# A change to a kernel

A Trainium2 kernel in raw Bass. Each change is traced through the code before it is run; then its result is given, and at the end why.

## The inputs

From the reference program:

~~~python
D_MODEL = 1024
BATCH = 1
SEQ = 256
DEPTH = 2
DEC_BATCH = 8
DEC_SEQ = 8
PAST_LEN = 1024
PAGE_SIZE = 128
H_A = 6
H_B = 6
H_C = 4
N_HEADS_TOT = H_A + H_B + H_C
D_HEAD = D_MODEL // N_HEADS_TOT
D_MIX = N_HEADS_TOT * D_HEAD
D_C = D_HEAD // 2
H_IDX = 8
D_IDX = D_HEAD
TOPK_MAX = 256
DIL_CFG = ((128, 1), (512, 4), (2048, 16))
A_WIN = 2048
N_BUCKETS = 32
MAX_DIST = 128
D_FF = 4 * D_MODEL
Q_BLOCK = 128
DN_ALPHA = (2 * DEPTH) ** 0.25
DN_BETA = (8 * DEPTH) ** -0.25
LN_EPS = 1e-5
PROJ_SIZES = (H_A * D_HEAD, H_A * D_HEAD, H_A * D_HEAD,
              H_B * D_HEAD, H_B * D_HEAD, H_B * D_HEAD,
              H_IDX * D_IDX, D_IDX, H_IDX,
              H_C * 2 * D_C, H_C * 2 * D_C, H_C * 2 * D_C)
N_IN = sum(PROJ_SIZES)
kernel_name = 'hybrid_dilated_dsa_diff_decoder'
~~~

The reference program's inputs, by name, type and shape:

~~~text
x_prompt: float32 [1, 256, 1024]
x_sample: float32 [8, 8, 1024]
cache_a_k: float32 [2, 8, 1024, 6, 64]
cache_a_v: float32 [2, 8, 1024, 6, 64]
cache_b_k: float32 [2, 80, 128, 6, 64]
cache_b_v: float32 [2, 80, 128, 6, 64]
cache_b_ik: float32 [2, 80, 128, 64]
cache_c_k: float32 [2, 80, 128, 4, 2, 32]
cache_c_v: float32 [2, 80, 128, 4, 64]
page_table: int32 [8, 8]
c_prompt: float32 [1, 1024]
c_sample: float32 [8, 1024]
rel_bias: float32 [32, 16]
w_ada_mix: float32 [2, 1024, 3072]
b_ada_mix: float32 [2, 3072]
w_in: float32 [2, 1024, 3656]
lam: float32 [2, 4, 32]
subln_g: float32 [2, 64]
w_o: float32 [2, 1024, 1024]
ln1_g: float32 [2, 1024]
ln1_b: float32 [2, 1024]
w_ada_mlp: float32 [2, 1024, 3072]
b_ada_mlp: float32 [2, 3072]
w_up: float32 [2, 1024, 4096]
w_down: float32 [2, 4096, 1024]
ln2_g: float32 [2, 1024]
ln2_b: float32 [2, 1024]
~~~

## The kernel

This version passes the check below. Parts that the changes do not touch are left out, as marked.

~~~python
import math
from contextlib import ExitStack
import numpy as np
import concourse.bass as bass
from concourse import mybir
F32 = mybir.dt.float32
BF16 = mybir.dt.bfloat16
I32 = mybir.dt.int32
ALU = mybir.AluOpType
ACT = mybir.ActivationFunctionType
AX_X = mybir.AxisListType.X
ds = bass.ds
P = 128
D = 1024
KD = D // P
DEPTH = 2
# ... lines 17 to 20 left out
T = TP + TS
# ... lines 22 to 42 left out
NZ = 22
VA, VB, VC = 0, 384, 768
KIWI = DH + HI
ADA_T, V_T, FEAT_T, WO_T, UP_T, DOWN_T = 24, 8, 20, 8, 32, 32
RING = 4
V_AT = ADA_T
FEAT_AT = V_AT + V_T
ADA2_AT = FEAT_AT + FEAT_T
WO_AT = ADA2_AT + ADA_T
UP_AT = WO_AT + WO_T
DOWN_AT = UP_AT + UP_T
TILES = DOWN_AT + DOWN_T
AT = {"mix": 0, "v": V_AT, "feat": FEAT_AT, "mlp": ADA2_AT, "wo": WO_AT, "up": UP_AT, "down": DOWN_AT}
def some(kind, l, first, last):
    return [(kind, l, i) for i in range(first, last)]
def weave(dense, ada):
    out, taken = [], 0
    for n, d in enumerate(dense):
        upto = len(ada) // 2 * (n + 1) // len(dense) * 2
        out += [d, *ada[taken:upto]]
        taken = upto
    return out
INDEXED = [QI + i for i in range(4)]
FEATS = [QA, QA + 1, QA + 2, KA, KA + 1, KA + 2, QC, KC]
LATE = [QC + 1, KC + 1, QB, QB + 1, QB + 2, KB, KB + 1, KB + 2]
MADE = INDEXED + [KI, WI] + FEATS + LATE
# ... lines 69 to 79 stand in the diff
START = [2, 1]
DOTS = [{6: 2, 7: 2, 8: 3, 9: 3, 10: 3, 11: 3}, {5: 2, 6: 2, 7: 2, 8: 2, 9: 2, 10: 3, 11: 3}]
def dots_behind(l, n):
    upto = [sum(c for m, c in DOTS[l].items() if m < x) for x in (n, n + 1)]
    return range(*upto)
FIRST = [t for q in (0, 2, 1, 3) for t in some("mix", 0, 4 * q, 4 * q + 4)]
INDEX = [[("feat", l, m) for m in INDEXED] for l in range(DEPTH)]
PROJ = [proj_tiles(l) for l in range(DEPTH)]
MID = [[("feat", l, m) for m in LATE] for l in range(DEPTH)]
HOMED = (3, 4, 5)
RINGED = [[t for i, t in enumerate(MID[l]) if i not in HOMED] for l in range(DEPTH)]
# ... lines 91 to 98 stand in the diff
G = 32
RC = 2 * G
A_W = NPG * HA * DH
ROW = 1024
K_AT, CK_AT, CV_AT, V_AT_ = 0, NPG * 384, NPG * 512, NPG * 640
SLOT = NPG * ROW
CHECKED = "every page number was checked where the indexer's keys of the first layer were loaded"
UNITS = 2 * NB
ITEMS = 16
PAGES = NPG * 16
PAIRS = NB // 2
HALF = PAST // 2
WIDTH = HALF + NT
P_ADA, P_LN, P_SUB, P_NLAM, P_COEF = 0, 48, 80, 81, 82
NPAR = 83
AT_O = [0, 1, 2, 4, 5, 6, 3, 7]
class Signal:
    def __init__(self, sem, per, depth=0, each=1):
        self.sem, self.per, self.each, self.spare = sem, per, each, depth * each
# ... lines 118 to 133 left out
def program(nc, a, out):
    ctx = ExitStack()
    with ctx:
        def sb(name, shape, dt=F32):
            return ctx.enter_context(nc.sbuf_tensor(name, shape, dt))
        def sem(name):
            return ctx.enter_context(nc.semaphore(name))
# ... lines 141 to 143 left out
        zT = sb("zT", [P, NZ, T])
# ... lines 145 to 148 left out
        ring = sb("ring", [P, RING, KD, P])
# ... lines 150 to 152 left out
        big = sb("big", [P, 2 * SLOT])
        kv = big[:, :].rearrange("p (s w) -> p s w", s=2)
# ... lines 155 to 157 left out
        uT = big[:, 0:FF // P * T].rearrange("p (m t) -> p m t", t=T)
        adarow = sb("adarow", [P, 512])
        PTi = adarow
        onehot = big[0:34, 0:NDIST]
        distb = big[0:H, 2048:2048 + NDIST]
        qs = sb("qs", [P, 2, P])
        qi = sb("qi", [P, PAIRS, 2, HI * NT])
        wall = sb("wall", [P, PAIRS, TS])
        rnew = sb("rnew", [P, PAIRS * NT])
        S = sb("S", [P, 2, L])
        znew = sb("znew", [P, 2 * (TS - NT) + NT])
        ptbuf = sb("ptbuf", [P, 9 * P])
        PT = ptbuf[:, :].rearrange("p (j r) -> p j r", j=9)
        osb = sb("osb", [P, P])
        workbuf = sb("workbuf", [P, 2 * WIDTH])
        work, scores = workbuf[:, 0:WIDTH], workbuf[:, WIDTH:2 * WIDTH]
        low, high = slice(0, TS), slice(TS, P)
        ahead = [x.rearrange("p (k m) -> p k m", k=KD)
                 for m in range(6) for x in (big[:, KD * P * (4 + m):KD * P * (5 + m)],
# ... lines 177 to 182 stand in the diff
        late_home = {i: x.rearrange("p (k m) -> p k m", k=KD) for i, x in zip(HOMED, (
            wkibuf[:, 0:KD * P], zT[:, QI:QI + 4, :].rearrange("p z t -> p (z t)")[:, 0:KD * P],
            oT[:, 4:8, :].rearrange("p k t -> p (k t)")[:, 0:KD * P]))}
        ik = [x[:, 0:PAST].rearrange("p (j w) -> p j w", j=NPG)
              for x in (*(big[:, FF // P * T + PAST * s:FF // P * T + PAST * s + PAST] for s in range(6)),
                        workbuf, ptbuf)]
        sel = sb("sel", [P, WIDTH], BF16)
        ranks = sb("ranks", [P, TOPK_S])
        bound = sb("bound", [P, 2])
        psc = sb("psc", [P, 384])
        psel = sb("psel", [P, 384], BF16)
        adaT = sb("adaT", [P, 2 * DEPTH, 24, NCOND])
        par_all = sb("par_all", [P, DEPTH, NPAR])
        gain = sb("gain", [P, KD, NCOND])
        shift = sb("shift", [P, KD, NCOND])
        sq = sb("sq", [P, 2, T])
        rstd = sb("rstd", [P, T])
        tmp = sq[:, 0, :]
# ... lines 201 to 223 left out
        mx = sb("mx", [P, 2, 4])
        nmx = sb("nmx", [P, 2, 4])
        sm = sb("sm", [P, 2, 4])
        rs = sb("rs", [P, 2, 4])
        mxi, nmxi, smi, rsi = (sb(f"{n}i", [P, 4]) for n in ("mx", "nmx", "sm", "rs"))
        psel_at = [TP, 0]
        dist_s = nc.dram_tensor("dist_sample", [H, REP, NDIST], F32, kind="Internal").ap()
        psf = ctx.enter_context(nc.psum_tensor("psf", [P, 8 * 512], F32))
        bank = [psf[:, 512 * i:512 * i + 512] for i in range(8)]
        passed = sem("passed")
        ld_cond = sem("ld_cond")
        ld_begin = sem("ld_begin")
        ld_first = sem("ld_first")
        ld_x = sem("ld_x")
        ld_const = sem("ld_const")
        ld_w = [sem(f"ld_w{s}") for s in range(RING)]
        ld_ahead = [sem(f"ld_ahead{m}") for m in range(6)]
# ... lines 241 to 246 stand in the diff
        ld_v = [sem(f"ld_v{s}") for s in range(2)]
        ld_ck = [sem(f"ld_ck{s}") for s in range(2)]
        ld_cv = [sem(f"ld_cv{s}") for s in range(2)]
        ld_dist = sem("ld_dist")
        st_dist = sem("st_dist")
        st_a = sem("st_a")
        st_state = sem("st_state")
        st_y = sem("st_y")
        zeroed = sem("zeroed")
        dist_ps = sem("dist_ps")
        dist_sb = sem("dist_sb")
        sig_exp = sem("sig_exp")
        silu_done = sem("silu_done")
        lam_sum = sem("lam_sum")
        lam_exp = sem("lam_exp")
        tile_used = sem("tile_used")
        ada_row = sem("ada_row")
        ada_tp = sem("ada_tp")
        ada_set = sem("ada_set")
# ... lines 266 to 339 left out
        def used(t):
            return PLACE[t] + 1
# ... lines 342 to 351 left out
        def gn_bank(c):
            return bank[(4, 2)[c]]
        def v_bank(g, tt):
            return (0, 1, 5, 6)[2 * g + tt]
        def up_bank(m):
            return bank[(5, 6, 0, 1)[m] if m < 4 else 6 + m % 2]
        def wo_bank(m):
            return bank[(5, 6, 0, 1)[m % 4]]
        def less_bank(k):
            return bank[k]
        def mean_bank(j):
            return bank[(2, 0)[j]]
        def square_bank(j):
            return bank[(7, 1)[j]]
        def ada_group(t):
            kind, l, i = t
            q = i // 4
            if kind == "mix" and l == 0 and q in (1, 2):
# ... lines 370 to 377 stand in the diff
        @block.sync
# ... lines 379 to 389 stand in the diff
                kind, l, i = FIRST[RING + m]
                sp.dma_start(ahead[m].rearrange("p k m -> p (k m)"), a["tiles"][l * TILES + AT[kind] + i]
                             ).then_inc(ld_ahead[m // 2], 16)
            def copy_cache(l, n):
                b, p0 = n // 4, 32 * (n % 4)
                sp.dma_start(out["cache_a"][l * NB + b, p0:p0 + 32, :],
                             a["cache_a"][l * NB + b, p0:p0 + 32, :]).then_inc(st_a, 16)
            def pages(b, why=None):
                sp.sem_inc(passed, 1)
                _, at = nc.values_load_multi_w_load_instructions(ptab[0:1, ds(b * NPG, NPG)], [mybir.EngineType.SP],
                                                                 min_val=0, max_val=N_PHYS - 1,
                                                                 skip_runtime_bounds_check_because=why)
                return at
            def load_pages(l, at, pool, w0, dst, signal, which=range(NPG)):
                for j in which:
                    sp.dma_start(dst[:, j, :], pool[ds(at[j] + l * N_PHYS, 1), :, w0:w0 + dst.shape[2]]
                                 .rearrange("o p w -> (o p) w")).then_inc(signal, 16)
            def load_ik(l, b):
# ... lines 408 to 420 left out
            def load_bias(n):
# ... lines 422 to 426 left out
                elif n < HA + HB + 2 * HC:
# ... lines 428 to 438 left out
            for t in FIRST[:RING]:
# ... lines 440 to 447 left out
            for l in range(DEPTH):
# ... lines 449 to 456 left out
                for n, t in enumerate(PROJ[l]):
# ... lines 458 to 464 left out
                    if t[0] == "mix" or t[0] == "mlp":
# ... lines 466 to 483 left out
                for t in RINGED[l][:RING - 1]:
                    load(t)
                def load_late(i):
                    sp.dma_start(late_home[i].rearrange("p k m -> p (k m)"),
                                 a["tiles"][l * TILES + AT["feat"] + LATE[i]]).then_inc(ld_late[i], 16)
# ... lines 489 to 503 left out
                load_keys(UNIT[2], at)
                for u in UNIT[:-2]:
                    then, after = UNIT[u.n + 2], UNIT[u.n + 3] if u.n + 3 < UNITS else None
                    at, was = pages(after.b, CHECKED) if after else None, at
                    if after:
                        sp.wait_ge(u_s.sem, u_s.done(l, u.n + 1))
                        load_keys(after, at)
                    if u.n + RING - 1 < len(RINGED[l]):
                        load(RINGED[l][u.n + RING - 1])
                    sp.wait_ge(u_o.sem, u_o.done(l, u.n))
                    if then.second:
                        load_b(l, then, was, 1)
                    else:
                        load_a(l, then, 1, 0, 1)
                    load_c(l, then, was, 1, range(NPG // 2 if then.second else NPG))
                for t in MIXOUT[l][:RING]:
                    load(t)
                sp.wait_ge(u_o.sem, u_o.done(l, UNITS - 1))
# ... lines 522 to 529 stand in the diff
                    if t[0] == "up" or t[0] == "down":
                        if d == 8:
                            sp.wait_ge(up_ps.sem, up_ps.done(l, 3))
                        if l + 1 < DEPTH and 8 <= d < 56 and d % 6 == 2:
                            load_ik(l + 1, d // 6 - 1)
                        if d % 2 == 1:
                            copy_cache(l, d // 2 - 2)
                        if d == 28:
                            sp.wait_ge(v_set.sem, v_set.done(l, 7))
                            sp.dma_start(out["vs"][l], vs[0:TS, :]).then_inc(st_state, 16)
                        if d == 30:
                            sp.dma_start(out["vp"][l], vp[:]).then_inc(st_state, 16)
# ... lines 542 to 547 stand in the diff
                            m = d // 2 - 24
                            sp.dma_start(index[m].rearrange("p k m -> p (k m)"),
                                         a["tiles"][(l + 1) * TILES + FEAT_AT + INDEXED[m]]).then_inc(ld_index[m], 16)
                        d += 1
                for t in GAP2[l]:
                    load(t)
                for n in range(4 * NB - 2, 4 * NB):
                    copy_cache(l, n)
            for k in range(1, KD, 2):
                if k < 6:
                    sp.wait_ge(ln_x.sem, ln_x.done(DEPTH - 1, KD + k))
                else:
                    sp.wait_ge(ln_y, 2)
                sp.dma_start(out["y"][:, k - 1:k + 1, :], xT[:, k - 1:k + 1, :]).then_inc(st_y, 16)
            sp.wait_ge(st_y, KD // 2 * 16)
            sp.wait_ge(st_a, DEPTH * 4 * NB * 16)
            sp.wait_ge(st_state, 48 * DEPTH)
        @block.gpsimd
        def _(pool):
# ... lines 567 to 589 left out
            for l in range(DEPTH):
# ... lines 591 to 596 left out
                for half in range(2):
                    q = slice(64 * half, 64 * half + 64)
                    for s in range(2):
                        tokens = zT[q, QI:QI + 4, TP:T].rearrange("p c (i s t) -> p s i c t", s=2, t=NT)
# ... lines 601 to 604 left out
                for u in UNIT:
# ... lines 606 to 608 left out
                    for half in range(2):
                        q = slice(64 * half, 64 * half + 64)
                        first = qs[q, u.s, NT * half:NT * half + NT]
                        pool.tensor_copy(bass.AP(first.tensor, first.offset, [list(first.ap[0]), [G, 3], [1, NT]]),
                                         zT[q, u.q:u.q + 3, t0:t0 + NT])
                        pool.drain()
                    for g in range(4):
                        q = slice(32 * g, 32 * g + 32)
                        pool.tensor_copy(qs[q, u.s, 3 * G + NT * g:3 * G + NT * g + NT], zT[q, u.qc, t0:t0 + NT])
# ... lines 618 to 623 left out
        def _(act):
# ... lines 625 to 632 left out
            def ada_out(t):
                n = ada_group(t)
                act.wait_ge(tile_used, used(t))
                if n:
                    act.wait_ge(ada_tp, n)
                act.activation(adarow[:], bank[3], ACT.Copy).then_inc(ada_row, 1)
            for g in range(4):
                ada_out(FIRST[4 * g + 3])
# ... lines 641 to 663 left out
            for l in range(DEPTH):
                if l:
                    act.wait_ge(st_state, 48 * l)
                def feature(m, ps):
                    if l and m in INDEXED:
                        act.wait_ge(index_ps, 4 * l - 4 + INDEXED.index(m) + 1)
                    elif m in LATE and LATE.index(m) in HOMED:
                        act.wait_ge(late_ps.sem, late_ps.done(l, HOMED.index(LATE.index(m))))
                    else:
                        act.wait_ge(tile_used, used(("feat", l, m)))
                    act.activation(zT[:, m, :], ps[:, 0:T], ACT.Copy, scale=zscale[:, m:m + 1]).then_inc(z_set.sem, 1)
# ... lines 675 to 677 left out
                for e in range(2):
                    ins = act.activation(zT[DH * e:DH * e + DH, KI, :], bank[0][0:DH, 0:T], ACT.Copy)
                ins.then_inc(z_set.sem, 1)
                act.activation(zT[0:HI, WI, :], bank[0][DH:KIWI, 0:T], ACT.Copy, scale=float(HI) ** -0.5
# ... lines 682 to 712 left out
                for t in PROJ[l]:
                    kind, _, i = t
                    if kind == "mix" or kind == "mlp":
                        if i % 4 == 3:
                            ada_out(t)
                        continue
                    if kind == "feat":
# ... lines 720 to 723 left out
                    if kind == "v" and i == V_T - 2:
                        exp_unit(UNIT[0])
                    if kind == "v" and i % 4 == 3:
                        g = i // 4
                        act.wait_ge(tile_used, used(t))
# ... lines 729 to 791 left out
                def squares(j, k):
                    act.wait_ge(res_set.sem, res_set.done(l, KD * j + k))
                    act.wait_ge(ln_acc.sem, ln_acc.free(l, (KD - 1) * j + k) if k < KD - 1
                                else ln_acc.done(l, (KD - 1) * j + k - 2))
                    act.activation(sq[:, k % 2, :], xT[:, k, :], ACT.Square).then_inc(ln_sq.sem, 1)
                def norm(j):
                    act.wait_ge(ln_m.sem, ln_m.done(l, j))
                    act.activation(rstd[:], mean_bank(j)[:, 0:T], ACT.Square).then_inc(ln_msq.sem, 1)
                    if j == 1 and l + 1 == DEPTH:
                        act.activation(hT[:, 0, :], mean_bank(j)[:, 0:T], ACT.Copy, scale=-1.0).then_inc(ln_mean, 1)
                    act.wait_ge(ln_var.sem, ln_var.done(l, j))
                    act.activation(rstd[:], rstd[:], ACT.Sqrt, bias=epsc[:]).then_inc(ln_std.sem, 1)
                    if j == 0 and GAP[l]:
                        ada_out(GAP[l][3])
                    if j == 1 and GAP2[l]:
                        ada_out(GAP2[l][3])
                    if j == 0 or l + 1 < DEPTH:
                        for k in range(KD):
# ... lines 810 to 815 stand in the diff
                            act.wait_ge(h_sample.sem, h_sample.done(l + j, KD * (1 - j) + k))
                        else:
                            act.wait_ge(ln_n.sem, ln_n.done(l, KD * j + k))
                        g = P_LN + 2 * KD * j + k
                        act.activation(xT[:, k, :], xT[:, k, :], ACT.Identity, scale=par_all[:, l, g:g + 1],
                                       bias=par_all[:, l, g + KD:g + KD + 1]).then_inc(ln_x.sem, 1)
                for k in range(KD):
                    squares(0, k)
                norm(0)
                for t in MLP[l]:
                    kind, _, m = t
                    if kind == "up":
                        if m < 4:
                            act.wait_ge(up_ps.sem, up_ps.done(l, m))
                        else:
                            act.wait_ge(tile_used, used(t))
                        act.wait_ge(up_set.sem, up_set.free(l, m))
                        act.activation(sq[:, m % 2, :], up_bank(m)[:, 0:T], ACT.Relu).then_inc(up_relu.sem, 1)
                    elif kind == "down":
                        if m % 4 == 3:
                            squares(1, m // 4)
                    elif m % 4 == 3:
                        ada_out(t)
                norm(1)
        @block.tensor
        def _(pe):
            for signal in (u_s, u_tp, u_o, i_tp, i_o, sc_ps):
                pe.sem_inc(signal.sem, signal.spare)
            def slot_of(t):
                r = ring_at(t)
                pe.wait_ge(ld_w[r % RING], 16 * (r // RING) + 16)
                return r % RING
            def wide(tile, kk):
                return tile.rearrange("p (e b) m -> p e (b m)", e=2)[:, kk, :]
            def h_wait(l, j, k):
                pe.wait_ge(h_prompt.sem, h_prompt.done(l, KD * j + k))
                pe.wait_ge(h_sample.sem, h_sample.done(l, KD * j + k))
            def chunk(t, ps, rhs):
                s = slot_of(t)
                for k in range(KD):
                    ins = pe.matmul(ps[:, 0:T], ring[:, s, k, :], rhs[:, k, :], start=k == 0, stop=k == KD - 1)
                ins.then_inc(tile_used, 1)
            def ada_tile(t):
                n, i = ada_group(t), t[2] % 4
                if i == 0 and n:
                    pe.wait_ge(ada_row, n)
                if t in FIRST[RING:]:
# ... lines 863 to 868 stand in the diff
                    c = 2 * i + kk
                    g = c % 4
                    ins = pe.matmul(bank[3][G * g:G * g + G, :], cz[:, c, :], wide(tile, kk), start=c < 4, stop=c >= 4)
                ins.then_inc(tile_used, 1)
                return n if i == 3 else None
            def ada_turn(n):
                pe.wait_ge(ada_row, n + 1)
                if n:
                    pe.wait_ge(ada_set, n)
                for q in range(4):
                    ins = pe.transpose(bank[4][:, P * q:P * q + P], adarow[:, P * q:P * q + P], ident[:])
                ins.then_inc(ada_tp, 1)
            def sums(l, j):
                pe.wait_ge(ln_acc.sem, ln_acc.done(l, (KD - 1) * (j + 1) - 1))
                pe.matmul(mean_bank(j)[:, 0:T], onesd[:], acc[:, 0, :], start=True, stop=False)
                pe.matmul(square_bank(j)[:, 0:T], onesd[:], acc[:, 1, :], start=True, stop=False)
                pe.wait_ge(res_set.sem, res_set.done(l, KD * j + KD - 1))
                pe.matmul(mean_bank(j)[:, 0:T], onesd[:], xT[:, KD - 1, :], start=False, stop=True).then_inc(ln_m.sem, 1)
# ... lines 887 to 897 left out
            for n, t in enumerate(FIRST):
                ada_tile(t)
                if n == 4:
                    pe.wait_ge(ld_begin, N_BEGIN)
                    ada_turn(0)
                if n in (7, 11):
                    ada_turn(n // 4)
                if n == 7:
                    for m, q in enumerate(INDEX[0]):
                        part_of_queries(m, q, range(KD // 2))
                if n == 11:
                    pe.wait_ge(ld_first, N_FIRST)
                    for c, (u0, u1) in enumerate(DIST):
                        pe.matmul(dist_ps_at(c), relb[:], big[0:34, u0:u1], start=True, stop=True).then_inc(dist_ps, 1)
            ada_turn(3)
            pe.wait_ge(zeroed, 2)
            for l in range(DEPTH):
                if l == 0:
                    for m, q in enumerate(INDEX[l]):
                        part_of_queries(m, q, range(KD // 2, KD)).then_inc(tile_used, 1)
                else:
# ... lines 919 to 924 stand in the diff
                            if k == KD - 1:
                                ins.then_inc(index_ps, 1)
                pe.wait_ge(ld_wki, 16 * l + 16)
                for k in range(KD):
                    ins = pe.matmul(bank[0][0:KIWI, 0:T], wki[:, k, DH:DH + KIWI], hT[:, k, :], start=k == 0, stop=k == KD - 1)
                ins.then_inc(z_ps.sem, 1)
                def prompt_dots(n):
                    qt, h = n // HI, n % HI
                    w = P if qt == 0 else TP
                    q = slice(64 * (h % 2), 64 * (h % 2) + 64)
                    pe.wait_ge(pd_relu.sem, pd_relu.free(l, n))
                    pe.matmul(bank[5 + n % 2][:, 0:w], zT[q, QI + h // 2, P * qt:P * qt + P], zT[q, KI, 0:w],
                              start=True, stop=True).then_inc(pd_ps.sem, 1)
                def pair_dots(i):
                    for b in (2 * i, 2 * i + 1):
                        pe.wait_ge(ld_ik[b], PAGES * l + PAGES)
                    pe.wait_ge(sd_relu.sem, sd_relu.free(l, i))
                    for q in range(2):
# ... lines 943 to 956 left out
                def beside(n):
                    d = n - START[l]
                    if n == 0:
# ... lines 960 to 963 left out
                        for qt in range(2):
                            pe.transpose(bank[7][:, HI * qt:HI * qt + HI], zT[0:HI, WI, P * qt:P * qt + P],
                                         ident[0:HI, 0:HI])
                        pe.matmul(bank[7][:, 64:128], rep[:], zT[0:HI, WI, TP:T], start=True, stop=True
# ... lines 968 to 973 left out
                    if d == 0:
                        for i in range(PAIRS):
                            for s in range(2):
                                t0 = TP + NT * (2 * i + s)
                                pe.matmul(bank[7][64 * s:64 * s + 64, 128 + NT * i:128 + NT * i + NT], qi[:, i, s, :],
                                          zT[:, KI, t0:t0 + NT], start=True, stop=True)
# ... lines 980 to 997 left out
                def logits(u):
# ... lines 999 to 1005 left out
                    for q in range(3):
# ... lines 1007 to 1009 left out
                        for c in range(4):
# ... lines 1011 to 1013 left out
                            else:
                                rhs = zT[:, u.k + c if c < 3 else u.kc, t0:t0 + NT]
# ... lines 1016 to 1060 left out
                def item_logits(n):
# ... lines 1062 to 1065 left out
                    for m in range(maps):
# ... lines 1067 to 1076 left out
                        ins = pe.matmul(dst, zT[q, cq, P * qt:P * qt + P], zT[q, ck, 0:w], start=True, stop=not topk)
# ... lines 1078 to 1098 left out
                                            PTi[:, 2 * P * kt + P * e:2 * P * kt + P * e + P], start=kt == 0,
                                            stop=kt == w // P - 1)
                    ins.then_inc(i_o.sem, 1)
                def mix_out(m, *ks):
                    s = slot_of(MIXOUT[l][m])
                    for k in ks:
                        ins = pe.matmul(wo_bank(m)[:, 0:T], ring[:, s, k, :], oT[:, AT_O[k], :], start=k == 0, stop=k == KD - 1)
                    return ins
                def part_of_late(i, ks):
                    if i in HOMED:
                        pe.wait_ge(ld_late[i], 16 * l + 16)
                        tile = late_home[i]
                    else:
                        tile = ring[:, slot_of(MID[l][i])]
                    for k in ks:
                        ins = pe.matmul(late_bank(i)[:, 0:T], tile[:, k, :], hT[:, k, :], start=k == 0, stop=k == KD - 1)
                    return ins
# ... lines 1116 to 1122 stand in the diff
                        n = ada_tile(t)
                        turned = n if n is not None else turned
                        continue
                    if kind == "feat":
                        if made == 1:
                            pe.wait_ge(z_set.sem, z_set.done(l, MADE_AT[WI]))
                        elif made:
                            pe.wait_ge(z_set.sem, z_set.done(l, MADE_AT[FEATS[made - 2]]))
                        chunk(t, feat_bank(made), hT)
                    else:
                        g, s = i // 4, i % 4
                        if i == 0:
                            pe.wait_ge(z_set.sem, z_set.done(l, MADE_AT[FEATS[-1]]))
                            pe.wait_ge(sc_copied.sem, sc_copied.done(l, 0))
                        if i == 4:
                            pe.wait_ge(pd_relu.sem, pd_relu.done(l, 2 * HI - 1))
                            pe.wait_ge(v_set.sem, v_set.done(l, 3))
                        slot = slot_of(t)
# ... lines 1141 to 1150 left out
                        ins.then_inc(tile_used, 1)
                    beside(made)
                    made += 1
                    if turned is not None:
                        ada_turn(turned)
                        turned = None
                    if kind == "v" and i == V_T - 2:
                        logits(UNIT[0])
                chunk(MID[l][0], late_bank(0), hT)
                for u in UNIT[:-1]:
# ... lines 1161 to 1169 left out
                    if u.n + 1 < len(LATE):
# ... lines 1171 to 1174 left out
                        part_of_late(i, range(KD // 2, KD)).then_inc(late_ps.sem if i in HOMED else tile_used, 1)
# ... lines 1176 to 1188 left out
                item_outputs(ITEMS - 1)
                for m in range(2, 4):
                    mix_out(m, 0, 1, 2)
                head_sums(0)
                turn_out(u)
                pe.wait_ge(u_out.sem, u_out.done(l, UNITS - 1))
                pe.wait_ge(i_out.sem, i_out.done(l, ITEMS - 1))
                for m in range(2):
                    mix_out(m, 3, 4, 5)
                head_sums(1)
                for m in range(2, 4):
                    mix_out(m, 3, 4, 5)
                pe.wait_ge(gn_set.sem, gn_set.done(l, 1))
                for m in range(4):
                    mix_out(m, 6, 7).then_inc(tile_used, 1)
                for m in range(4, KD):
                    pe.wait_ge(res_set.sem, res_set.done(l, m - 4))
                    mix_out(m, *range(KD)).then_inc(tile_used, 1)
# ... lines 1207 to 1223 stand in the diff
                        pe.wait_ge(up_relu.sem, up_relu.free(l, i))
                        chunk(t, up_bank(i), hT)
                    elif kind == "down":
                        m, q = i // 4, i % 4
                        if i == 0:
                            pe.wait_ge(up_set.sem, up_set.done(l, FF // P - 1))
                        if q == 0 and m >= 2:
                            pe.wait_ge(res_set.sem, res_set.done(l, KD + m - 2))
                        s = slot_of(t)
                        for k in range(KD):
                            ins = pe.matmul(bank[6 + m % 2][:, 0:T], ring[:, s, k, :], uT[:, KD * q + k, :],
                                            start=q + k == 0, stop=q == 3 and k == KD - 1)
                        ins.then_inc(tile_used, 1)
                    else:
                        n = ada_tile(t)
                        turned = n if n is not None else turned
                        continue
                    if turned is not None:
                        ada_turn(turned)
                        turned = None
                if turned is not None:
                    ada_turn(turned)
# ... lines 1246 to 1253 stand in the diff
                pe.matmul(less_bank(k)[:, 0:T], ident[:], hT[:, 0, :], start=False, stop=True).then_inc(ln_less, 1)
        @block.vector
        def _(dve):
            for signal in (pd_acc, u_logit, u_out, i_logit, i_out, up_set, ln_acc):
                dve.sem_inc(signal.sem, signal.spare)
            dve.wait_ge(sig_exp, 1)
            dve.tensor_scalar(sgm[:], sgm[:], 1.0, None, ALU.add)
            dve.drain()
            dve.reciprocal(sgm[:], sgm[:])
            dve.drain()
            dve.wait_ge(zeroed, 1)
            dve.tensor_tensor(cz[:, :, 0:NCOND], cT[:], sgm[:], ALU.mult).then_inc(silu_done, 1)
            dve.wait_ge(ld_begin, N_BEGIN)
            def ada_add(t):
                kind, l, i = t
                j, q = (1 if kind == "mlp" else 0), i // 4
                dve.wait_ge(ada_tp, ada_group(t) + 1)
# ... lines 1271 to 1285 left out
            ada_add(FIRST[3])
            ada_add(FIRST[7])
# ... lines 1288 to 1295 left out
            ada_add(FIRST[11])
            for c, (u0, u1) in enumerate(DIST):
                dve.wait_ge(dist_ps, c + 1)
                dve.tensor_copy(distb[:, u0:u1], dist_ps_at(c)).then_inc(dist_sb, 1)
            ada_add(FIRST[15])
# ... lines 1301 to 1394 left out
            def take8(taken):
                eight = ranks[:, 8 * taken:8 * taken + 8]
# ... lines 1397 to 1427 left out
            for l in range(DEPTH):
# ... lines 1429 to 1445 left out
                    dve.scalar_tensor_tensor(psc[:, at:at + w], S[:, n % 4 // 2, 256 * (n % 2):256 * (n % 2) + w],
                                             wiq[:, qt, h:h + 1],
                                             cmask[:, TP - w:TP] if h == 0 else psc[:, at:at + w], ALU.mult, ALU.add
                                             ).then_inc(pd_acc.sem, 1)
                    dve.drain()
                blocks = [(psel_at[0], P), (psel_at[1], TP)]
                def prompt_take8():
                    for e, (at, w) in enumerate(blocks):
                        dve.max(m8[:, e, :], psc[:, at:at + w])
                    dve.drain()
                    for e, (at, w) in enumerate(blocks):
                        dve.match_replace(psc[:, at:at + w], m8[:, e, :], psc[:, at:at + w], TAKEN)
                    dve.drain()
                def read_logits(u):
                    dve.wait_ge(u_s.sem, u_s.done(l, u.n))
                    dve.wait_ge(u_tp.sem, u_tp.free(l, u.n))
                    dve.sem_inc(passed, 1)
                    dve.tensor_tensor_reduce(out=S[:, 0, :], in0=psf[:, 0:L], in1=sbias[u.second][:], scale=1.0,
# ... lines 1464 to 1470 stand in the diff
                        turned = t if i % 4 == 3 else turned
                        continue
                    if made == START[l] + PAIRS:
                        dve.wait_ge(sc_sum.sem, sc_sum.done(l, 0))
                        dve.memset(work[low, HALF:WIDTH], TAKEN)
                        dve.tensor_copy(work[:, 0:HALF], bank[2])
                        dve.tensor_tensor(work[high, HALF:WIDTH], bank[7][0:TS, 256:256 + NT], smask[:], ALU.add
                                          ).then_inc(sc_copied.sem, 1)
                        dve.drain()
                        dve.tensor_copy(scores, work)
                    for k in dots_behind(l, made):
                        weigh(k)
                    if turned is not None:
                        ada_add(turned)
                        turned = None
                    if kind == "v" and i == V_T - 2:
                        if l == 0:
                            dve.wait_ge(ld_dist, N_DIST)
                        read_logits(UNIT[0])
                    while taken < (made - START[l] - PAIRS) * 2:
                        take8(taken)
                        taken += 1
                    made += 1
# ... lines 1494 to 1566 left out
                early = taken
                for u in UNIT[:-1]:
# ... lines 1569 to 1591 left out
                    while taken < upto:
                        take8(taken)
                        taken += 1
# ... lines 1595 to 1607 left out
                item_out(ITEMS - 1)
                place_outputs(UNIT[-1])
                dve.drain()
                head_squares(1)
                gains(l, 0)
                head_norm(0)
                head_norm(1)
                if l:
                    dve.wait_ge(ln_x.sem, ln_x.done(l - 1, 2 * KD - 1))
                for m in range(KD):
                    dve.wait_ge(tile_used, used(MIXOUT[l][m]))
                    residual(l, 0, m)
                norm(l, 0)
                if GAP[l]:
                    ada_add(GAP[l][3])
                turned = None
                for t in MLP[l]:
                    kind, _, i = t
# ... lines 1626 to 1635 stand in the diff
                            residual(l, 1, i // 4)
                    else:
                        turned = t if i % 4 == 3 else turned
                        continue
                    if turned is not None:
                        ada_add(turned)
                        turned = None
                if turned is not None:
                    ada_add(turned)
                norm(l, 1)
                if GAP2[l]:
                    ada_add(GAP2[l][3])
def bucket(dist):
    exact, n_buckets, far = 16, 32, 128
    n = max(dist, 0)
    if n < exact:
        return n
    return min(exact + int(math.log(n / exact) / math.log(far / exact) * (n_buckets - exact)), n_buckets - 1)
# ... lines 1654 to 1691 left out
def kernel(**inputs):
# ... lines 1693 to 1701 left out
    at = dict(zip(names, np.cumsum((0,) + sizes[:-1])))
    tiles, wki = [], []
    for l in range(DEPTH):
        part = {n: v["w_in"][l][:, at[n]:at[n] + s] for n, s in zip(names, sizes)}
        tiles += [wide(v["w_ada_mix"][l]),
# ... lines 1707 to 1711 left out
    def turned(k):
# ... lines 1713 to 1715 left out
    ca = np.stack([turned(v["cache_a_k"].reshape(-1, P, 384)), v["cache_a_v"].reshape(-1, P, 384)])
# ... lines 1717 to 1724 left out
    arrays = {
        "x": xs.reshape(T, KD, P).transpose(2, 1, 0), "cond": cond.reshape(NCOND, KD, P).transpose(2, 1, 0),
        "rel_bias": v["rel_bias"], "lam": v["lam"].reshape(1, -1), "page_table": v["page_table"].reshape(1, -1),
        "params": params, "tiles": np.concatenate(tiles), "wki": np.stack(wki),
        "cache_a": ca.reshape(2, DEPTH * NB, NPG, P, -1).transpose(1, 3, 0, 2, 4).reshape(DEPTH * NB, P, -1),
        "pool_bk": turned(v["cache_b_k"].reshape(n_pool, P, 384)), "pool_bv": v["cache_b_v"].reshape(n_pool, P, 384),
        "pool_ck": turned(v["cache_c_k"].reshape(n_pool, P, 256)), "pool_cv": v["cache_c_v"].reshape(n_pool, P, 256),
# ... lines 1732 to 1738 left out
    for name, x in arrays.items():
        x = np.ascontiguousarray(x)
        feeds[f"in_{name}"] = x
        ins[name] = nc.dram_tensor(f"in_{name}", x.shape, mybir.dt.from_np(x.dtype), kind="ExternalInput").ap()
    outs = {n: nc.dram_tensor(f"out_{n}", s, F32, kind="ExternalOutput").ap() for n, s in shapes.items()}
# ... lines 1744 to 1764 left out
~~~

## The check

Each version is built for the chip and then run in the instruction-level simulator with its race detector on. The run must end, and the outputs must be finite and agree with the reference within bounds. A version can fail by a data race, a semaphore race, a deadlock, NaN or inf, wrong values, a read of memory that it has not written, or a refusal by the build. The simulator fills memory that was never written with NaN and refuses most reads of bytes that still belong to an earlier tile.

## Change 1, to the kernel above

~~~diff
--- before.py
+++ after.py
@@ -69,11 +69,13 @@
 MADE_AT = {m: n for n, m in enumerate(MADE)}
 BESIDE = [(some("mix", 0, 16, ADA_T) if l == 0 else []) + some("mlp", l, 0, 16) for l in range(DEPTH)]
 GAP = [some("mlp", l, 16, 20) for l in range(DEPTH)]
-GAP2 = [some("mix", l + 1, 20, ADA_T) if l + 1 < DEPTH else [] for l in range(DEPTH)]
+GAP2 = [some("mix", l + 1, 16, 20) if l + 1 < DEPTH else [] for l in range(DEPTH)]
+MORE = [some("mlp", l, 20, ADA_T) for l in range(DEPTH)]
+MORE2 = [some("mix", l + 1, 20, ADA_T) if l + 1 < DEPTH else [] for l in range(DEPTH)]
 def mlp_tiles(l):
     dense = some("up", l, 0, UP_T) + some("down", l, 0, DOWN_T)
-    mix = some("mix", l + 1, 0, 20) if l + 1 < DEPTH else []
-    return dense[:4] + weave(dense[4:8], some("mlp", l, 20, ADA_T)) + weave(dense[8:60], mix) + dense[60:]
+    mix = some("mix", l + 1, 0, 16) if l + 1 < DEPTH else []
+    return dense[:8] + weave(dense[8:60], mix) + dense[60:]
 def proj_tiles(l):
     dense = [("feat", l, m) for m in FEATS] + some("v", l, 0, V_T)
     return dense[:1] + weave(dense[1:13], BESIDE[l]) + dense[13:]
@@ -91,8 +93,11 @@
 MIXOUT = [some("wo", l, 0, WO_T) for l in range(DEPTH)]
 MLP = [mlp_tiles(l) for l in range(DEPTH)]
 STREAM = FIRST + [t for l in range(DEPTH) for t in (*(INDEX[l] if l == 0 else []), *PROJ[l], *RINGED[l], *MIXOUT[l], *GAP[l],
-                                                    *MLP[l][4:], *GAP2[l])]
+                                                    *MORE[l], *MLP[l][4:], *GAP2[l], *MORE2[l])]
 PLACE = {t: n for n, t in enumerate(STREAM)}
+HOUSED = {t: i for l in range(DEPTH) for m in (MORE[l], MORE2[l]) for i, t in enumerate(m)}
+RINGS = [t for n, t in enumerate(STREAM) if t not in HOUSED and not RING <= n < len(FIRST)]
+RING_AT = {t: n for n, t in enumerate(RINGS)}
 DIST0 = L - 1
 NDIST = DIST0 + P
 REP = 16
@@ -177,6 +182,8 @@
                                              zT[:, :, :].rearrange("p z t -> p (z t)")[:, KD * P * m:KD * P * (m + 1)])]
         spare = [big[:, FF // P * T + KD * P * m:FF // P * T + KD * P * (m + 1)].rearrange("p (k m) -> p k m", k=KD)
                  for m in range(4)]
+        more = [[x[:, KD * P * m:KD * P * (m + 1)].rearrange("p (k m) -> p k m", k=KD) for m in range(4)]
+                for x in (big[:, 6 * KD * P:], zT[:, :, :].rearrange("p z t -> p (z t)"))]
         index = [x.rearrange("p (k m) -> p k m", k=KD)
                  for whole in (oT[:, :, :].rearrange("p k t -> p (k t)"), vp[:, :, :].rearrange("p e d -> p (e d)"))
                  for x in (whole[:, 0:KD * P], whole[:, KD * P:2 * KD * P])]
@@ -241,6 +248,7 @@
         ld_up = [sem(f"ld_up{m}") for m in range(4)]
         ld_index = [sem(f"ld_index{m}") for m in range(4)]
         ld_wki = sem("ld_wki")
+        ld_more = [sem(f"ld_more{j}") for j in range(2)]
         ld_late = {i: sem(f"ld_late{i}") for i in HOMED}
         ld_ik = [sem(f"ld_ik{b}") for b in range(NB)]
         ld_k = [sem(f"ld_k{s}") for s in range(2)]
@@ -370,8 +378,7 @@
                 q = 3 - q
             return 12 * l + (6 if kind == "mlp" else 0) + q
         def ring_at(t):
-            n = PLACE[t]
-            return n if n < RING else n - len(FIRST) + RING
+            return RING_AT[t]
         def loaded(l, u):
             i = u.n // 2
             return (128 + 4 * PAGES) * l + (128 + PAGES * (i - 3) if u.second else 32 * (i + 1))
@@ -379,11 +386,9 @@
         def _(sp):
             def load(t):
                 kind, l, i = t
-                n, r = PLACE[t], ring_at(t)
-                if RING <= r < 2 * RING:
-                    sp.wait_ge(tile_used, r - RING + 1)
-                elif r >= RING:
-                    sp.wait_ge(tile_used, n - RING + 1)
+                r = ring_at(t)
+                if r >= RING:
+                    sp.wait_ge(tile_used, used(RINGS[r - RING]))
                 sp.dma_start(ring[:, r % RING].rearrange("p k m -> p (k m)"),
                              a["tiles"][l * TILES + AT[kind] + i]).then_inc(ld_w[r % RING], 16)
             def load_ahead(m):
@@ -522,8 +527,14 @@
                 for m in range(4):
                     sp.dma_start(spare[m].rearrange("p k m -> p (k m)"), a["tiles"][l * TILES + UP_AT + m]
                                  ).then_inc(ld_up[m], 16)
+                def load_more(t, j):
+                    kind, at, i = t
+                    sp.dma_start(more[j][HOUSED[t]].rearrange("p k m -> p (k m)"), a["tiles"][at * TILES + AT[kind] + i]
+                                 ).then_inc(ld_more[j], 16)
                 for t in MIXOUT[l][RING:] + GAP[l]:
                     load(t)
+                for t in MORE[l]:
+                    load_more(t, 0)
                 d = 4
                 for t in MLP[l][4:]:
                     load(t)
@@ -542,6 +553,8 @@
                         if d == 34:
                             sp.wait_ge(z_set.sem, z_set.done(l, NZ - 1))
                             sp.dma_start(out["z"][l], zT[:, KA:KI + 1, :]).then_inc(st_state, 16)
+                        if MORE2[l] and d in (53, 55, 56, 57):
+                            load_more(MORE2[l][max(0, d - 54)], 1)
                         if l + 1 < DEPTH and d in (48, 50, 52, 54):
                             if d == 52:
                                 sp.wait_ge(st_state, 48 * l + 48)
@@ -810,6 +823,7 @@
                             act.wait_ge(ln_n.sem, ln_n.done(l, KD * j + k))
                             act.activation(hT[:, k, 0:TP], xT[:, k, 0:TP], ACT.Identity, scale=gain[:, k, 0:1],
                                            bias=shift[:, k, 0:1]).then_inc(h_prompt.sem, 1)
+                        ada_out((MORE, MORE2)[j][l][3])
                     for k in range(KD if j == 0 or l + 1 < DEPTH else 6):
                         if j == 0 or l + 1 < DEPTH:
                             act.wait_ge(h_prompt.sem, h_prompt.done(l + j, KD * (1 - j) + k))
@@ -863,6 +877,10 @@
                     m = PLACE[t] - RING
                     pe.wait_ge(ld_ahead[m // 2], 32)
                     tile = ahead[m]
+                elif t in HOUSED:
+                    j = 0 if t[0] == "mlp" else 1
+                    pe.wait_ge(ld_more[j], 64 * t[1] + 64 if j == 0 else 64 * t[1])
+                    tile = more[j][HOUSED[t]]
                 else:
                     tile = ring[:, slot_of(t)]
                 for kk in range(2):
@@ -919,6 +937,8 @@
                     for m in range(4):
                         pe.wait_ge(ld_index[m], 16 * l)
                     for k in range(KD):
+                        if k == 2:
+                            ada_turn(n)
                         h_wait(l, 0, k)
                         for m in range(4):
                             ins = pe.matmul(in_bank(m)[:, 0:T], index[m][:, k, :], hT[:, k, :], start=k == 0, stop=k == KD - 1)
@@ -1116,7 +1136,7 @@
                 def head_sums(c):
                     pe.wait_ge(gn_sq.sem, gn_sq.done(l, c))
                     pe.matmul(gn_bank(c)[:, 0:T], oneshd[:], sq[:, c, :], start=True, stop=True).then_inc(gn_ps.sem, 1)
-                turned, made = None, 0
+                turned, made = turned if l else None, 0
                 for t in PROJ[l]:
                     kind, _, i = t
                     if kind == "mix" or kind == "mlp":
@@ -1207,17 +1227,18 @@
                 sums(l, 0)
                 for t in GAP[l]:
                     n = ada_tile(t)
-                if GAP[l]:
-                    ada_turn(n)
+                for t in MORE[l]:
+                    turned = ada_tile(t)
                 for m in range(4):
                     pe.wait_ge(ld_up[m], 16 * l + 16)
                 for k in range(KD):
+                    if k == 2:
+                        ada_turn(n)
                     h_wait(l, 1, k)
                     for m in range(4):
                         ins = pe.matmul(up_bank(m)[:, 0:T], spare[m][:, k, :], hT[:, k, :], start=k == 0, stop=k == KD - 1)
                         if k == KD - 1:
                             ins.then_inc(up_ps.sem, 1)
-                turned = None
                 for t in MLP[l][4:]:
                     kind, _, i = t
                     if kind == "up":
@@ -1246,8 +1267,8 @@
                 sums(l, 1)
                 for t in GAP2[l]:
                     n = ada_tile(t)
-                if GAP2[l]:
-                    ada_turn(n)
+                for t in MORE2[l]:
+                    turned = ada_tile(t)
             pe.wait_ge(ln_mean, 1)
             for k in range(2, KD):
                 pe.matmul(less_bank(k)[:, 0:T], ident[:], xT[:, k, :], start=True, stop=False)
@@ -1464,7 +1485,7 @@
                                              scalar=-3e38, op0=ALU.add, op1=ALU.max, accum_out=mx[:, u.s, 0:1])
                     dve.drain()
                     dve.tensor_scalar(nmx[:, u.s, 0:1], mx[:, u.s, 0:1], -1.0, None, ALU.mult).then_inc(u_logit.sem, 1)
-                turned, made, taken = None, 0, 0
+                turned, made, taken = MORE2[l - 1][3] if l else None, 0, 0
                 for t in PROJ[l]:
                     kind, _, i = t
                     if kind == "mix" or kind == "mlp":
@@ -1626,10 +1647,13 @@
                     if kind == "up":
                         dve.wait_ge(up_relu.sem, up_relu.done(l, i))
                         dve.tensor_tensor(uT[:, i, :], sq[:, i % 2, :], sq[:, i % 2, :], ALU.mult).then_inc(up_set.sem, 1)
+                        if i == 4:
+                            turned = MORE[l][3]
                     elif kind == "down":
                         if i == 3:
                             dve.wait_ge(ln_x.sem, ln_x.done(l, KD - 1))
                         if i == 4 * KD - 1 and l + 1 < DEPTH:
+                            dve.drain()
                             gains(l, 1)
                         if i % 4 == 3:
                             dve.wait_ge(tile_used, used(t))
~~~

### Trace

1. The hunks in order.
- Tables: `GAP2` becomes mix 16..19. `MORE` (mlp 20..23) and `MORE2` (mix 20..23 of l+1) are new. `mlp_tiles` weaves 16 mix tiles into `dense[8:60]`.
- `STREAM` gains both. `HOUSED`, `RINGS` and `RING_AT` are new.
- `more`: two homes of four tiles, in `big` from column 6144 and in `zT` from column 0. `ld_more` adds two semaphores.
- `ring_at` and `load` now use `RING_AT` and `used(RINGS[r - RING])`.
- SP issues `load_more(t, 0)` after the GAP loads, and `load_more(.., 1)` at d 53, 55, 56, 57.
- ACT runs `ada_out` of MORE/MORE2 after the prompt part of `hT`.
- PE gets a housed branch in `ada_tile`; `ada_turn(n)` moves to k == 2 of the index and up loops. `turned` is carried into `PROJ` and `MLP[4:]`, and MORE2 tiles come at the layer's end.
- DVE starts `PROJ` with `turned = MORE2[l - 1][3]`, sets it to `MORE[l][3]` at up 4, and gains a drain before `gains(l, 1)`.

2. Does the count of `tile_used` match `PLACE`? STREAM per layer runs PROJ, RINGED, MIXOUT, GAP, MORE, MLP[4:], GAP2, MORE2. PE runs GAP, MORE, up 0..3 (which increment `up_ps` only), MLP[4:], GAP2, MORE2, then the index tiles of layer 1 (`index_ps` only), then PROJ. Each `ada_tile` increments `tile_used` once. The orders agree.

3. Ring positions. `RINGS` drops places 4..15 and the housed tiles. FIRST[0..3] get r = 0..3 and INDEX[0] gets r = 4..7; r = 4 waits for `used(FIRST[0])` = 1, as the old `r - RING + 1` did. The first ring tile after MORE is up 4. Its predecessor four ring places back is GAP[0] (GAP has four tiles), so the wait is for `used(GAP[l][0])`, which is exact. The next three wait for GAP 1..3, and up 8 waits for up 4, whose place includes the four MORE tiles. `slot_of` waits on `ld_w[r % 4]` for 16*(r//4)+16 with the same r, and the SP issue order follows RINGS. This closes.

4. Group numbers: `12*l + (6 if mlp) + q`. GAP[0] is 10, MORE[0] 11, mix 0..15 of layer 1 are 12..15, GAP2 16, MORE2 17, beside of layer 1 18..21, GAP[1] 22, MORE[1] 23. The `ada_out` order on ACT is 10 and 11 in norm(0), 12..15 in MLP, 16 and 17 in norm(1), then 18 on. `ada_row` counts therefore equal group + 1.

5. Is there a cycle in the middle of layer 0?
- PE: GAP, then MORE's first tile waits `ada_row` 11, given by ACT's `ada_out(GAP[l][3])` after `Sqrt`, which precedes the `hT` writes and needs `tile_used` of the last GAP tile and `ada_tp` 10.
- PE at k == 2 has passed `h_wait` for k 0 and 1, then `ada_turn(10)` waits `ada_row` 11 and `ada_set` 10, both earlier.
- ACT `ada_out(MORE[0][3])` waits `tile_used` and `ada_tp` 11. All its `h_prompt` increments are already issued, so PE reaches k == 2 without it.
- PE after up 4: `ada_turn(11)` waits `ada_row` 12 and `ada_set` 11. DVE runs norm(l, 0), then `ada_add(GAP[l][3])` on `ada_tp` 11.
- DVE at up 4 needs `up_relu`, then `ada_add` of group 11 waits `ada_tp` 12. PE's up chunk 4 comes before its turn and does not need it.

No cycle appears. `turned` is 11 from the last MORE tile, since `ada_tile` returns n only for i == 3, and `n` stays 10 because the MORE loop assigns `turned`.

6. Layer boundary. After GAP2, `n` = 16; MORE2 gives `turned` = 17. MORE2's first tile waits `ada_row` 17, from `ada_out(GAP2[l][3])`, before the `hT` writes. The index loop reaches k == 2 and runs `ada_turn(16)` with `ada_set` 16 from DVE's add of group 15 behind down 28. ACT's `ada_out(MORE2[0][3])` then has `ada_tp` 17. PE enters PROJ with `turned` 17, turns it behind the first feat, and DVE adds it behind its first feat. The first beside tile of layer 1 waits `ada_row` 18, already given. For l = 1, the ACT call with j == 1 sits inside `if j == 0 or l + 1 < DEPTH`, so the empty MORE2[1] is never indexed; PE's loop over it is empty and `n` is not used afterwards.

7. PSUM. MORE writes bank 3 and its last reader, ACT, is behind `ada_row`. The turns write bank 4 amid open sums in `up_bank(0..3)` = 5, 6, 0, 1: disjoint. By the PSUM page a `first_mm` clears only its own bank, so no open sum is disturbed. For the index loop, `in_bank` is left out. ACT now reads bank 3 while the index matmuls run, and bank 4 is written among them. In layer 0, `part_of_queries` leaves its sums open between n == 7 and the later ADA tiles and turns of banks 3 and 4; if it uses `in_bank`, those banks are excluded. `feat_bank` is also left out. The feat chain waits for `FEATS[made - 2]`, so each bank is emptied before the next use but one, while turns in PROJ already write bank 4. This points to bank 4 being free, though the printed lines do not settle it.

8. Bytes of `more[0]`. T = 320 follows from TP = 256 and TS = 64, so `uT` is 32*320 = 10240 columns; `more[0]` is 6144..10239, under uT m = 19..31. DVE writes uT[19] after `up_relu` 19, after ACT's wait on `used(up 19)`, after PE's MORE reads. Before the load these columns held V of slot 0 and K of slot 1. SP stands behind `u_o.done(l, UNITS - 1)`, and PE matmuls complete in order, so the pages' readers are finished. The `spare` tiles start at 10240 and `ik` homes do too; no overlap. Closed.

9. Bytes of `more[1]`: zT flat 0..4095 of 22*320 = 7040, so zT rows 0..12. Is the store `out["z"]` at d == 34 still reading them? SP waits `st_state` 48*l+48 at d == 52, which covers the three stores, and the first MORE2 load is at d == 53. Indices: max(0, -1) = 0, then 1, 2, 3. Each is reached once, as d advances only on up/down tiles. The attention readers on PE and the Pool copies lie behind `u_o` and MIXOUT. At the other end, ACT rewrites zT in layer 1 only after `index_ps` or later `tile_used`, both behind PE's MORE2 reads.

10. `ld_more`: four DMAs of 16 each. Home 0 waits 64, then 128; home 1 waits 64*t[1] = 64 with t[1] = 1. Each is the full total of the transfers that share the semaphore. The l = 1 increments follow PE's earlier wait through `u_o`.

11. Values. `gains(l, 1)` at down 31 needs mix 0..15. weave gives its last pair behind dense[59] (down 27), 8*52//52*2 = 16, and DVE adds group 15 behind down 28. The new `dve.drain()` separates the adds from `gains`. Groups 10 and 11 hold gates, first read in `residual(l, 1, 0)` at down 3 and `residual(l, 1, 4)` at down 19; groups 16 and 17 are read in layer 1's mix residual. Each group is added before that. The up 4 assignment on DVE cannot collide with a mix tile, since these start behind dense[8].

12. Weighing. The riskiest new access is the load of MORE2 into `zT` while the z store may be in flight; `sp.wait_ge(st_state, 48 * l + 48)` at d == 52 closes it. Home 0 is closed by the `u_o` wait and `up_relu`. What remains open is the unseen `in_bank` and `feat_bank` against banks 3 and 4, where the layer 0 sequence argues for safety. The forecast is a pass.

Verdict before the run: it passes the check (chance of passing: 85 in 100).

### Result

The version passed the check. It also gave the right result on a Trainium2 chip.

## Why change 1 passed

A near version failed with a data race:

~~~text
RaceCondition: Single-core race (core 0)
READ(adaT) without proper synchronization with prior op WRITE(adaT) which is DVE instruction #674, but this READ is only synchronized with DVE instructions through #673.
Prior Instruction I-15174 : DVE TensorScalarPtr out=[dt.float32@adaT_set+540:[[864, 128], [1, 36]]] in=[dt.float32@adaT_set+540:[[864, 128], [1, 36]], 1, dt.float32@par_all_set+95:[[166, 128], [1, 4], [0, 9]]] op0=AluOpType.add reverse0=False op1=AluOpType.add reverse1=False apply_transpose=False is_tensor_scalar_addr=False is_scalar_tensor_tensor=True is_tensor_tensor_scan=False negate_second_output=False  update:S[ada_set]++1
[cut]
~~~

From that version to this one:

~~~diff
--- before.py
+++ after.py
@@ -1654,4 +1654,5 @@
                             dve.wait_ge(ln_x.sem, ln_x.done(l, KD - 1))
                         if i == 4 * KD - 1 and l + 1 < DEPTH:
+                            dve.drain()
                             gains(l, 1)
                         if i % 4 == 3:
~~~

The easiest break was the RAW on `adaT` between two DVE steps. The change weaves only mix 0..15, so the last pair follows `dense[59]`, down 27. DVE adds group 15 behind down 28, does nothing for down 29 and 30, and at down 31 reaches `gains(l, 1)`. `dve.drain()` now stands between.

The near version lacks only that line. Its message names the write: `adaT_set+540`, 36 wide, of 864 per partition. 540 = 2*216 + 12*9, which is layer 1's mix chunks 12..15, group 15. The reader was ordered only through DVE #673, and the write is #674. The message cuts off the reader; `gains` is likely, its body being left out.

Before the change, 20 mix tiles were woven. Tile 15 followed `dense[49]`, down 17, and was added behind down 18, with residuals at 19, 23 and 27 before `gains`. The add behind down 28 was chunks 16..19, likely gate columns that `gains` does not read.

The rule is in the message and the VectorE page: queue order alone does not make a same-engine read-after-write safe. The near version on a chip: not run.

The home in `zT` holds through the `st_state` wait at d == 52, before the first load at d == 53.

The trace in hindsight. The forecast was right. Step 11 decided it: it placed group 15's add behind down 28 and named the drain before `gains`, though step 12 ranked the `zT` load as riskier.

Step 9 is false in "only after `index_ps` or later `tile_used`": homed late features wait on `late_ps`, and KI and WI have their own copies from bank 0. The PE matmuls behind them still follow the MORE2 reads in program order. Step 11 is false in "these start behind dense[8]": 8*(n+1)//52 first reaches 1 at n = 6, so the first mix pair follows `dense[14]`, up 14; the conclusion stands.

Step 7 rested on the left-out `in_bank` and `feat_bank`; the pass and the chip run settle that doubt for this kernel.

To carry over. When work is moved out of a woven DVE stream, find which write now comes last before each later DVE read of the same buffer, and check that a drain or a semaphore wait separates them.
